# A change to a kernel

A Trainium2 kernel in Tile for eight cores. Each change is traced through the code before it is run; then its result is given, and at the end why.

## The inputs

From the reference program:

~~~python
D_MODEL = 1024
BATCH = 1
SEQ = 512
DEPTH = 2
DA_HEADS = 4
DA_QK_DIM = 64
DA_V_DIM = 2 * DA_QK_DIM
RET_HEADS = 4
RET_QK_DIM = 64
RET_V_DIM = 64
RET_CHUNK = 128
SC_WIDTH = 256
SC_GROUPS = 4
CONV_W = 3
D_FF = 2816
REL_BUCKETS = 32
REL_MAX_DIST = 128
ROPE_THETA = 10000.0
Q_BLOCK = 128
EPS = 1e-6
N_BRANCH = 3
DA_QK_W = DA_HEADS * 2 * DA_QK_DIM
DA_V_W = DA_HEADS * DA_V_DIM
RET_QK_W = RET_HEADS * RET_QK_DIM
RET_V_W = RET_HEADS * RET_V_DIM
IN_SPLITS = (DA_QK_W, DA_QK_W, DA_V_W,
             RET_QK_W, RET_QK_W, RET_V_W, RET_V_W,
             SC_WIDTH, SC_WIDTH, SC_WIDTH,
             N_BRANCH * D_MODEL)
IN_WIDTH = 2 * DA_QK_W + DA_V_W + 2 * RET_QK_W + 2 * RET_V_W + 3 * SC_WIDTH + N_BRANCH * D_MODEL
kernel_name = "hybrid_gated_diffattn_retention_shortconv"
_drawn_inputs = setup_float32
def setup_float32(seed: int = 0) -> dict:
    key = jax.random.key(0)
    ks = jax.random.split(key, 24)
    f32 = jnp.float32
    nrm = lambda k, shape, s: jax.random.normal(k, shape, f32) * s
    gain = lambda k, shape: 1.0 + 0.05 * jax.random.normal(k, shape, f32)
    return {
        "x": nrm(ks[0], (BATCH, SEQ, D_MODEL), 1.0),
        "rel_bias": nrm(ks[1], (REL_BUCKETS, DA_HEADS), 0.5),
        "norm_mix_g": gain(ks[2], (DEPTH, D_MODEL)),
        "w_in": nrm(ks[3], (DEPTH, D_MODEL, IN_WIDTH), D_MODEL ** -0.5),
        "b_gate": nrm(ks[4], (DEPTH, N_BRANCH * D_MODEL), 0.02),
        "da_q_norm_g": gain(ks[5], (DEPTH, DA_QK_DIM)),
        "da_k_norm_g": gain(ks[6], (DEPTH, DA_QK_DIM)),
        "da_lambda": nrm(ks[7], (DEPTH, 4, DA_QK_DIM), 0.1),
        "da_subln_g": gain(ks[8], (DEPTH, DA_V_DIM)),
        "ret_norm_g": gain(ks[9], (DEPTH, RET_V_DIM)),
        "sc_conv_w": nrm(ks[10], (DEPTH, CONV_W, SC_WIDTH), CONV_W ** -0.5),
        "sc_conv_b": nrm(ks[11], (DEPTH, SC_WIDTH), 0.02),
        "w_branch_da": nrm(ks[12], (DEPTH, DA_V_W, D_MODEL), DA_V_W ** -0.5),
        "w_branch_ret": nrm(ks[13], (DEPTH, RET_V_W, D_MODEL), RET_V_W ** -0.5),
        "w_branch_sc": nrm(ks[14], (DEPTH, SC_WIDTH, D_MODEL), SC_WIDTH ** -0.5),
        "w_out": nrm(ks[15], (DEPTH, D_MODEL, D_MODEL), 0.5 * D_MODEL ** -0.5),
        "norm_ffn_g": gain(ks[16], (DEPTH, D_MODEL)),
        "w_ffn_in": nrm(ks[17], (DEPTH, D_MODEL, 2 * D_FF), D_MODEL ** -0.5),
        "ffn_conv_w": nrm(ks[18], (DEPTH, CONV_W, D_FF), CONV_W ** -0.5),
        "ffn_conv_b": nrm(ks[19], (DEPTH, D_FF), 0.02),
        "w_ffn_out": nrm(ks[20], (DEPTH, D_FF, D_MODEL), 0.5 * D_FF ** -0.5),
    }
def setup_float32(seed=0):
    import zlib
    import numpy as np
    out = dict(_drawn_inputs(seed))
    spreads = {}
    factors = {'b_gate': 8.0,
     'da_q_norm_g': 3.538,
     'da_k_norm_g': 3.935,
     'da_subln_g': 3.94,
     'ret_norm_g': 4.405,
     'sc_conv_b': 7.136,
     'ffn_conv_b': 7.273}
    for name, (base, spread) in spreads.items():
        noise = np.random.default_rng([zlib.crc32(name.encode()), seed]).standard_normal(out[name].shape)
        drawn = base * np.exp(spread * noise) if base else spread * noise
        out[name] = __import__('jax').numpy.asarray(drawn.astype(out[name].dtype))
    for name, factor in factors.items():
        out[name] = (out[name] * factor).astype(out[name].dtype)
    return out
def setup_inputs():
    return {k: jnp.asarray(v).astype(jnp.bfloat16) for k, v in setup_float32(0).items()}
~~~

## The kernel

This version passes the check below. Parts that the changes do not touch are left out, as marked.

~~~python
import math
import numpy as np
import ml_dtypes
import concourse.bass as bass
from concourse import mybir
G8 = [list(range(8))]
AF = mybir.ActivationFunctionType
ALU = mybir.AluOpType
AX = mybir.AxisListType
BF = mybir.dt.bfloat16
F32 = mybir.dt.float32
HF = mybir.dt.float16
S, D, FF = 512, 1024, 2816
H = 2
TH = 4 // H
RW = 16 * TH
NG = 128 // RW
CW = D // NG
JB = CW // 128
NS = TH * 128
EW = 128 // NG
VW = 32 // NG
OW = EW + 2 * VW
EPS = 1e-6
PRIO = {
# ... lines 26 to 34 left out
    "rg": ((1.71, 8.1), (0.73, 5.62)),
    "sc": ((9.43, 4.09), (9.43, 4.09)),
    "ffn": ((10.46, 10.26), (10.46, 12.22)),
    "bulk": ((4.13, 7.38), (4.13, 6.83)),
    "gates": ((15.1, 8.74), (10.69, 8.74)),
}
FT = [(0, 128), (128, 128), (256, 96)]
def input_shard_spec():
    c8 = ("core_a", "core_b", "hbm")
    return {
        "rel_bias": (None, ("core_a", "core_b")),
        "sc_conv_w": (None, None, c8),
        "sc_conv_b": (None, c8),
        "ffn_conv_w": (None, None, c8),
        "ffn_conv_b": (None, c8),
        "w_ffn_out": (None, c8, None),
    }
def _bucket(n):
    nf = np.maximum(n, 1).astype(np.float32)
    large = 16 + (np.log(nf / np.float32(16)) / np.float32(math.log(8.0)) * np.float32(16)).astype(np.int32)
    return np.where(n < 16, n, np.minimum(large, 31))
# ... lines 56 to 81 left out
def kernel(tc, ins, outs):
    nc = tc.nc
    P, SP = nc.gpsimd, nc.sync
    class InOrder:
        def __init__(self, engine):
            self.engine, self.last = engine, None
        def __getattr__(self, name):
            f = getattr(self.engine, name)
            if name in ("dma_start", "partition_id"):
                return f
            def call(*args, **kw):
                inst = f(*args, **kw)
                if self.last is not None:
                    tc.add_manual_dep(inst.ins, self.last, mybir.DependencyInfo(mybir.DependencyClass.NoSync, mybir.DependencyReason.DATA), reason="issue order")
                self.last = inst.ins.name
                return inst
            return call
    V, A, T = InOrder(nc.vector), InOrder(nc.scalar), InOrder(nc.tensor)
    pid = SP.partition_id()
    tb = {k: nc.inline_tensor(v, name="tab_" + k) for k, v in _tables().items()}
    scratch = nc.dram_tensor("toep", [128, 640], BF)
    def coll(out, in_, kind, pat, stream, **sizes):
        with tc.collective(replica_groups=G8, shared_outs=[out], sems=1, stream=stream) as cc:
            (recv,) = cc.sems
            inc = cc.remote_dma_broadcast_einops(out, in_, remote_sem=recv, sizes=sizes or None, **{kind: pat})
            cc.wait_inc(recv, inc, acquire=[out])
    from contextlib import ExitStack
    with ExitStack() as es:
        cp = es.enter_context(tc.sbuf_pool(name="const", bufs=1))
# ... lines 111 to 118 left out
        xs = ap_.tile([64, D], BF, name="xs")
# ... lines 120 to 122 left out
        xr = [ap_.tile([128, CW], F32, name=f"xr{hf}") for hf in range(H)]
        idh = cp.tile([128, 128], HF, name="idh")
        A.dma_start(out=idh[:], in_=tb["idh"][:, :])
        vr = cp.tile([32, 128], BF, name="vr")
        A.dma_start(out=vr[0:16, :], in_=ins["norm_mix_g"].rearrange("l (k p) -> (l k) p", p=128))
        A.dma_start(out=vr[16:32, :], in_=ins["norm_ffn_g"].rearrange("l (k p) -> (l k) p", p=128))
        ones = cp.tile([1, 128], BF, name="ones")
        V.memset(ones[:], 1.0)
        mhalf = cp.tile([128, 8], F32, name="mhalf")
        V.memset(mhalf[:], -0.5)
        epsc = cp.tile([128, 1], F32, name="epsc")
        V.memset(epsc[:], EPS)
        warm = cp.tile([1, 1], F32, name="warm")
        A.preload_act_table_set("natural_log_exp_and_others")
        A.activation(warm[:], epsc[0:1, :], AF.Ln)
        idn = cp.tile([128, 128], BF, name="idn")
        V.tensor_copy(idn[:], idh[:])
        sel = cp.tile([128, 128], F32, name="sel")
        gcol = cp.tile([128, 32], F32, name="gcol")
        p_ = pt.tile([128, 512], BF, tag="tr", name="p_")
# ... lines 143 to 145 left out
        cs = cp.tile([128, 4, 128], HF, name="cs")
        dec = cp.tile([128, 512], BF, name="dec")
        qr = cp.tile([4, 64], BF, name="qr")
        scr = cp.tile([8, 32], BF, name="scr")
        fcr = cp.tile([8, 352], BF, name="fcr")
        lam_r = cp.tile([128, 2, 4, 64], BF, name="lam_r")
        bg = cp.tile([1, 2, 3, 128], BF, name="bg")
        gdaf = cp.tile([128, 2, 128], BF, name="gdaf")
        gref = cp.tile([128, 2, 64], BF, name="gref")
        rb = cp.tile([33, 1], BF, name="rb")
        oh = cp.tile([33, 640], BF, name="oh")
        rbb = cp.tile([33, 128], BF, name="rbb")
        tv = cp.tile([128, 640], BF, name="tv")
        Bt = cp.tile([128, 512], BF, name="Bt")
        qcol = cp.tile([64, 4], F32, name="qcol")
        qsc = cp.tile([128, 2], F32, name="qsc")
        sccol = cp.tile([32, 8], F32, name="sccol")
        fcol = cp.tile([128, 3, 8], F32, name="fcol")
        lp = cp.tile([128, 2, 2, 64], F32, name="lp")
        ls = cp.tile([128, 2, 2], F32, name="ls")
        nlam = cp.tile([128, 2], F32, name="nlam")
        gdas = cp.tile([128, 2, EW], F32, name="gdas")
        gres = cp.tile([128, 2, 2, VW], F32, name="gres")
        def consts_dma():
            V.memset(rb[32:33, :], -1e30)
            P.dma_start(out=rb[0:32, :], in_=ins["rel_bias"][:, :])
            P.dma_start(out=oh[:], in_=tb["oh"][:, :])
            P.dma_start(out=cs[:], in_=tb["cs"][:, :, :])
            P.dma_start(out=qr[0:2, :], in_=ins["da_q_norm_g"][:, :])
            P.dma_start(out=qr[2:4, :], in_=ins["da_k_norm_g"][:, :])
            P.dma_start(out=scr[0:6, :], in_=ins["sc_conv_w"].rearrange("l k c -> (l k) c"))
            P.dma_start(out=scr[6:8, :], in_=ins["sc_conv_b"][:, :])
        def consts_attn():
            V.tensor_copy(rbb[:], rb[:, 0:1].to_broadcast([33, 128]))
            pv = pb.tile([128, 2, 512], F32, tag="big", name="pv")
# ... lines 181 to 186 left out
            p_ = pt.tile([128, 512], BF, tag="tr", name="p_")
# ... lines 188 to 191 left out
            p_ = pt.tile([128, 512], BF, tag="tr", name="p_")
            T.transpose(p_[0:32, 0:8], scr[:], idn[0:8, 0:8])
            V.tensor_copy(sccol[:], p_[0:32, 0:8])
        def late_dma():
            SP.dma_start(out=fcr[0:6, :], in_=ins["ffn_conv_w"].rearrange("l k c -> (l k) c"))
            SP.dma_start(out=fcr[6:8, :], in_=ins["ffn_conv_b"][:, :])
            SP.dma_start(out=lam_r[:], in_=ins["da_lambda"].rearrange("l f d -> (l f d)").partition_broadcast(128).rearrange("p (l f d) -> p l f d", l=2, f=4))
            SP.dma_start(out=gdaf[:], in_=ins["da_subln_g"].rearrange("l d -> (l d)").partition_broadcast(128).rearrange("p (l d) -> p l d", l=2))
            SP.dma_start(out=gref[:], in_=ins["ret_norm_g"].rearrange("l d -> (l d)").partition_broadcast(128).rearrange("p (l d) -> p l d", l=2))
            SP.dma_start(out=sel[:], in_=tb["sel"][:, :])
        def consts_late():
            for i, (c0, cn) in enumerate(FT):
                yield "T", 0.1, {"acq": "tr"}
                p_ = pt.tile([128, 512], BF, tag="tr", name="p_")
# ... lines 206 to 222 left out
        gs = [ap_.tile([128, 2 + S], BF, name=f"gs{i}") for i in range(3)]
        for i in range(3):
            V.memset(gs[i][:, 0:2], 0.0)
        cx = ap_.tile([32, 2 + S], F32, name="cx")
        V.memset(cx[:, 0:2], 0.0)
        W = {}
        loads = []
        def load(out, in_, after=None):
            inst = SP.dma_start(out=out, in_=in_)
            if after:
                tc.add_manual_dep(inst.ins, after, mybir.DependencyInfo(mybir.DependencyClass.Sync, mybir.DependencyReason.DATA), reason="exchange first")
            depth = 3 if len(loads) > 23 else 7
            if len(loads) >= depth:
                tc.add_manual_dep(inst.ins, loads[-depth], mybir.DependencyInfo(mybir.DependencyClass.Sync, mybir.DependencyReason.DATA), reason="load depth")
            loads.append(inst.ins.name)
        def load_in(l, part, half=None):
            h = pid // 2
            if part == 0 and not half:
                W["in", l] = wp.tile([128, 8, 928], BF, tag="w_in", name="w_in")
# ... lines 242 to 257 left out
        def load_mid(l, part):
            if part == 0:
                wda = wp.tile([128, NG, D], BF, tag="w_da", name="w_da")
# ... lines 261 to 263 left out
                wre = wp.tile([8 * VW, NG, D], BF, tag="w_re", name="w_re")
# ... lines 265 to 267 left out
                wsc = wp.tile([128, 2, D], BF, tag="w_sc", name="w_sc")
                s = ins["w_branch_sc"][l].rearrange("(r w p) c -> r p w c", r=8, w=2)
                for r in range(8):
                    load(out=wsc[r * 16:(r + 1) * 16], in_=s[r])
                W["da", l], W["re", l], W["sc", l] = wda, wre, wsc
            else:
                wo = wp.tile([128, NG, JB, D], BF, tag="w_o", name="w_o")
# ... lines 275 to 280 left out
        def load_ffn(l):
            wf = wp.tile([128, 8, 704], BF, tag="w_f", name="w_f")
            src = ins["w_ffn_in"][l].rearrange("(k p) c -> p k c", p=128)
            for k in range(0, 8, 4):
                load(out=wf[:, k:k + 4, 0:352], in_=src[:, k:k + 4, bass.ds(pid * 352, 352)])
                load(out=wf[:, k:k + 4, 352:704], in_=src[:, k:k + 4, bass.ds(FF + pid * 352, 352)])
            w2 = wp.tile([128, 3, D], BF, tag="w_f2", name="w_f2")
            for i, (c0, cn) in enumerate(FT):
                load(out=w2[0:cn, i, :], in_=ins["w_ffn_out"][l, c0:c0 + cn, :])
            W["f", l], W["f2", l] = wf, w2
        HOP = {"T": 0.3, "V": 0.2, "A": 0.2, "P": 0.2}
        free = {"T": 0.0, "V": 0.0, "A": 0.0, "P": 0.0}
        slots = {"big": [0.0], "at": [0.0] * 3, "mx": [0.0], "tr": [0.0] * 2}
        done = {}
        tasks = []
        def prio(kind, l, hf):
            return PRIO[kind][l][hf]
        class Task:
            def __init__(self, key, gen, prio, at=0.0):
                self.key, self.gen, self.prio = key, gen, prio
                self.ready, self.engine = at, None
                self.ask = None
                self.step()
            def step(self):
                try:
                    self.ask = next(self.gen)
                except StopIteration:
                    self.ask = None
                    done[self.key] = self.ready
        def spawn(key, gen, prio, at=0.0):
            task = Task(key, gen, prio, at)
            if task.ask is not None:
                tasks.append(task)
            after(key) if task.ask is None else None
            return task
        clock = [0.0]
        TICK = 3.413
        columns = {}
        def pe_time(start, cost):
            now, left = start, cost / 0.5128
            while left > 1e-6:
                k = int(now / TICK)
                rate = 0.5128 if columns.get(k - 1, 0.0) >= 3.06 else 0.8333
                n = min(left, ((k + 1) * TICK - now) / rate + 1e-6)
                columns[k] = columns.get(k, 0.0) + n
                now += n * rate
                left -= n
            return now
        def drive():
            while tasks:
                best = None
                for n, task in enumerate(tasks):
                    ask = task.ask
                    if ask[0] == "W":
                        if any(k not in done for k in ask[1]):
                            continue
                        est = max([task.ready] + [done[k] + ask[2] for k in ask[1]])
                    else:
                        est = task.ready + (HOP[ask[0]] if ask[0] != task.engine else 0.0)
                        est = max(est, free[ask[0]])
                        if len(ask) > 2 and "acq" in ask[2]:
                            have = slots[ask[2]["acq"]]
                            if not have:
                                continue
                            est = max(est, min(have) + HOP["T"])
                    k = (est, task.prio, n)
                    if best is None or k < best[0]:
                        best = (k, task)
                (est, _, _), task = best
                ask = task.ask
                clock[0] = est
                if ask[0] == "W":
                    task.ready, task.engine = est, None
                    task.step()
                else:
                    opt = ask[2] if len(ask) > 2 else {}
                    if "acq" in opt:
                        have = slots[opt["acq"]]
                        have.remove(min(have))
                    end = pe_time(est, ask[1]) if ask[0] == "T" else est + ask[1]
                    free[ask[0]] = end
                    task.ready, task.engine = end, ask[0]
                    if "rel" in opt:
                        slots[opt["rel"]].append(end)
                    task.step()
                if task.ask is None:
                    tasks.remove(task)
                    after(task.key)
        hT = {}
        got = {}
        kv = {}
        frs = {}
        def gather(hf, hs, key):
            ht = ap_.tile([128, 8 * TH, 8, 16], HF, tag=f"hT{key}{hf}", name=f"hT{key}{hf}")
            with tc.collective(replica_groups=G8, shared_outs=[ht[:]], sems=2, stream=f"h{hf}") as cc:
                incs = []
                for recv, m in zip(cc.sems, (0, 4 * TH)):
                    incs.append(cc.remote_dma_broadcast_einops(ht[:, m:m + 4 * TH], hs[:, m:m + 4 * TH], remote_sem=recv, repeat="R p m a -> S p m R a"))
                for recv, inc, m in zip(cc.sems, incs, (0, 4 * TH)):
                    cc.wait_inc(recv, inc, acquire=[ht[:, m:m + 4 * TH]])
            return ht
        def first_norm():
            junk = wk.tile([64, 512], F32, tag="junk0", bufs=1, name="junk0")
            junk2 = wk.tile([64, 512], F32, tag="junk1", bufs=1, name="junk1")
            ss = sm.tile([128, 1], F32, tag="ss", name="ss")
            sv = sm.tile([128, 1], F32, tag="sv", name="sv")
            A.activation(junk[:, 0:512], xs[:, 0:512], AF.Square, scale=1.0 / 32, accum_out=ss[0:64])
            V.scalar_tensor_tensor(junk2[:], xs[:, 512:1024], 1.0 / D, xs[:, 512:1024], ALU.mult, ALU.mult, accum_out=sv[0:64])
            V.tensor_scalar(sv[0:64], sv[0:64], EPS, None, ALU.add)
            rs = sm.tile([128, 1], F32, tag="rs", name="rs")
            A.activation(rs[0:64], ss[0:64], AF.Ln, bias=sv[0:64])
            A.activation(rs[0:64], rs[0:64], AF.Exp, scale=-0.5)
            hb = wk.tile([64, D], HF, tag="hb0", bufs=1, name="hb0")
            A.preload_act_table_set("exp_and_others")
            V.tensor_scalar(hb[:], xs[:], rs[0:64], None, ALU.mult)
            tp = pt.tile([128, 512], HF, tag="tr", name="tp0")
            for j in range(8):
                T.transpose(tp[:, j * 64:(j + 1) * 64], hb[:, j * 128:(j + 1) * 128], idh[0:64, 0:64])
            for hf in range(H):
                if hf:
                    yield
                hs = wk.tile([128, 8, RW], HF, tag="hs", name="hs")
                V.tensor_tensor(
                    hs[:], tp[:].rearrange("p (k w) -> p k w", k=8)[:, :, hf * RW:(hf + 1) * RW],
                    gcol[:, 0:8].unsqueeze(2).to_broadcast([128, 8, RW]), ALU.mult,
                )
                hT["a", 0, hf] = gather(hf, hs[:].rearrange("p k (t a) -> p (k t) a", a=16), "a")
        def norm_and_gather(l, hf, gbase, key):
            x = xr[hf]
            yield "A", 0.4
            junk = wk.tile([128, CW], F32, tag="junk", name="junk")
            ss = sm.tile([128, 1], F32, tag="ss", name="ss")
            A.activation(junk[:], x[:], AF.Square, scale=1.0 / 32, accum_out=ss[:])
            yield "T", 0.25, {"acq": "tr"}
            pm = pt.tile([128, 512], F32, tag="tr", name="pm")
            T.matmul(pm[:, 0:1], lhsT=sel[:], rhs=ss[:], start=True, stop=True)
            yield "V", 0.07, {"rel": "tr"}
            ms = sm.tile([128, 1], F32, tag="ms", name="ms")
            V.tensor_scalar(ms[:], pm[:, 0:1], EPS, None, ALU.add)
            yield "P", 0.5
            rs = sm.tile([128, 1], F32, tag="rs", name="rs")
            P.tensor_tensor(rs[:], ms[:], mhalf[:, 0:1], ALU.pow)
            yield "V", 0.27
            hb = wk.tile([128, CW], HF, tag="hb", name="hb")
            V.tensor_scalar(hb[:], x[:], rs[:], None, ALU.mult)
            yield "T", 0.2, {"acq": "tr"}
            tp = pt.tile([128, 512], HF, tag="tr", name="tp")
            for j in range(JB):
                T.transpose(tp[:, j * 128:(j + 1) * 128], hb[:, j * 128:(j + 1) * 128], idh[:])
            yield "V", 0.34, {"rel": "tr"}
            hs = wk.tile([128, 8, RW], HF, tag="hs", name="hs")
            V.tensor_tensor(
                hs[:].rearrange("p (n j) w -> p j n w", n=NG),
                tp[:, 0:JB * 128].rearrange("p (j n w) -> p j n w", j=JB, n=NG),
                gcol[:, gbase:gbase + 8].rearrange("p (n j) -> p j n", n=NG).unsqueeze(3).to_broadcast([128, JB, NG, RW]),
                ALU.mult,
            )
            hT[key, l, hf] = gather(hf, hs[:].rearrange("p k (t a) -> p (k t) a", a=16), key)
        def h_rhs(ht, k):
            return ht[:, k * TH:(k + 1) * TH].rearrange("p t r a -> p (t r a)")
        def h_lhs(ht, k, t):
            return ht[:, k * TH + t].rearrange("p r a -> p (r a)")
        def bulk(l, hf):
            if l:
                yield "W", [("add", 0, hf)], 2.2
                yield "W", [("add", 0, hf), ("ffn", 0, 1)] + ([("bulk", 1, 0)] if hf else []), 0.0
            elif hf:
                yield "W", [("bulk", 0, 0)], 0.0
            w = W["in", l]
            ht = hT["a", l, hf]
            split = (l, hf) == (0, 1)
            tags = ("mx", "at") if split else ("big", None)
            prs = []
            order = [(t, k) for t in range(TH) for k in range(8)]
            if (l, hf) == (0, 0):
                order.sort(key=lambda tk: tk[1] // 4)
            if 1:
                for t, k in order:
                    if k % 2 == 0:
                        yield "T", 0.46, ({"acq": tags[t]} if k == 0 and tags[t] else {})
                    if (t, k) == (0, 0):
                        if hf == 0:
                            kv["k", l] = ap_.tile([128, S], HF, tag="kT", name="kT")
                            kv["v", l] = ap_.tile([128, 4, 160], BF, tag="vall", name="vall")
                        osd = wk.tile([128, NG, TH, OW], BF, tag="osd", name="osd")
                        got["osd", l, hf] = osd
                        if not split:
                            pr = pb.tile([128, 2, 512], F32, tag="big", name="pr")
                            prs = [(pr[:], 0, "big")]
                    if split and k == 0:
                        pr = (pa if t else px_).tile([128, 1, 512], F32, tag=tags[t], name="pr1")
                        prs.append((pr[:], t, tags[t]))
                    T.matmul(pr[:, 0 if split else t, 0:448], lhsT=h_lhs(ht, k, t), rhs=w[:, k, 0:448], start=k == 0, stop=k == 7)
            spawn(("qk", l, hf), qk_part(l, hf, prs, osd), prio("qk", l, hf), free["T"])
            yield "T", 1.05, {"acq": "at"}
            psc = pa.tile([128, 512], F32, tag="at", name="psc")
            for k in range(8):
                T.matmul(psc[0:96, 0:NS], lhsT=w[:, k, 448:544], rhs=h_rhs(ht, k), start=k == 0, stop=k == 7)
            spawn(("sc", l, hf), sc_part(l, hf, psc), prio("sc", l, hf), free["T"])
        def gates(l, hf):
            yield "W", [("bulk", l, hf)] + ([("gates", l, 0)] if hf else []), 0.0
            if (l, hf) == (0, 0):
                yield "W", [("gate weights",)], 0.0
            w = W["in", l]
            ht = hT["a", l, hf]
            osg = wk.tile([128, NG, TH, 3 * EW], BF, tag="osg", name="osg")
            for t in range(TH):
                for k in range(8):
                    if k % 2 == 0:
                        yield "T", 0.6 if k == 0 else 0.4, ({"acq": "at"} if k == 0 else {})
                    if k == 0:
                        pg = pa.tile([128, 512], F32, tag="at", name="pg")
                        T.matmul(pg[:, 0:384], lhsT=ones[:], rhs=bg[0:1, l].rearrange("p b c -> p (b c)"), start=True, stop=False)
                    T.matmul(pg[:, 0:384], lhsT=h_lhs(ht, k, t), rhs=w[:, k, 544:928], start=False, stop=k == 7)
                spawn(("gate", l, hf, t), gate_part(l, hf, osg, pg, t), prio("gate", l, hf), free["T"])
        def gate_part(l, hf, osg, pg, t):
            yield "A", 0.4, {"rel": "at"}
            A.activation(
                osg[:, :, t, :].rearrange("p n (b c) -> p n b c", b=3),
                pg[:, 0:384].rearrange("p (b n c) -> p n b c", b=3, n=NG), AF.Tanh, scale=0.5,
            )
            if t == TH - 1:
                yield "W", [("gate", l, hf, 0)], 0.0
                org = ap_.tile([128, 8, 3 * EW], BF, tag=f"org{hf}", name=f"org{hf}")
                coll(org[:], osg[:].rearrange("p n t c -> p (n t) c"), "rearrange", "R (S a) m c -> S (m a) R c", f"g{hf}", a=16)
                got["org", l, hf] = org
        def qk_part(l, hf, prs, osd):
            vall = kv["v", l]
            parts = [(pr[:, :, 0:256].rearrange("p t (x c) -> p t x c", x=2), pr, slice(t0, t0 + TH // len(prs))) for pr, t0, _ in prs]
            k_ = len(prs)
            d = lambda full: full / k_ + 0.1 * (k_ > 1)
            sq = wk.tile([128, TH, 2, 64], F32, tag="sq", name="sq")
            for qk, pr, ts in parts:
                yield "A", d(0.27)
                A.activation(sq[:, ts], qk[:, :, :, 0:64], AF.Square, scale=0.125)
            yield "V", 0.4
            ss = sm.tile([128, TH * 2], F32, tag="qss", name="qss")
            V.reduce_sum(ss[:].rearrange("p (t x) -> p t x", x=2), sq[:], axis=AX.X)
            V.tensor_scalar(ss[:], ss[:], EPS, None, ALU.add)
            yield "P", 0.0
            rs = sm.tile([128, TH * 2], F32, tag="qrs", name="qrs")
            P.tensor_tensor(rs[:], ss[:], mhalf[:, 0:TH * 2], ALU.pow)
            rt = wk.tile([128, TH, 32], F32, tag="rt", name="rt")
            for qk, pr, ts in parts:
                yield "A", d(0.32)
                A.copy(vall[:, hf * TH + ts.start:hf * TH + ts.stop, :], pr[:, :, 256:416])
                yield "A", d(0.1)
                A.activation(rt[:, ts], pr[:, :, 416:448], AF.Tanh, scale=0.5)
            qkb = wk.tile([128, TH, 2, 128], HF, tag="qkb", name="qkb")
            ct = cs[:, hf * TH:(hf + 1) * TH, :]
            ra = wk.tile([128, TH, 2, 64], F32, tag="ra", name="ra")
            rb_ = wk.tile([128, TH, 2, 64], F32, tag="rb_", name="rb_")
            for qk, pr, ts in parts:
                n = ts.stop - ts.start
                yield "V", d(0.34)
                V.tensor_tensor(ra[:, ts], qk[:, :, :, 64:128], ct[:, ts, 0:64].unsqueeze(2).to_broadcast([128, n, 2, 64]), ALU.mult)
                yield "V", d(0.4)
                V.tensor_tensor(rb_[:, ts, :, 0:32], qk[:, :, :, 96:128], ct[:, ts, 64:96].unsqueeze(2).to_broadcast([128, n, 2, 32]), ALU.mult)
                V.tensor_tensor(rb_[:, ts, :, 32:64], qk[:, :, :, 64:96], ct[:, ts, 96:128].unsqueeze(2).to_broadcast([128, n, 2, 32]), ALU.mult)
            for qk, pr, ts in parts:
                n = ts.stop - ts.start
                yield "V", d(0.34)
                V.tensor_tensor(
                    qkb[:, ts, :, 0:64], qk[:, :, :, 0:64],
                    rs[:].rearrange("p (t x) -> p t x", x=2)[:, ts].unsqueeze(3).to_broadcast([128, n, 2, 64]), ALU.mult,
                )
            yield "V", 0.34
            V.tensor_tensor(qkb[:, :, :, 64:128], ra[:], rb_[:], ALU.add)
            got["qkb", l, hf] = qkb
            spawn(("rg", l, hf), rg_part(osd, rt, prs), prio("rg", l, hf), free["V"])
        def rg_part(osd, rt, prs):
            for pr, t0, tag in prs:
                yield "V", 0.2 / len(prs), {"rel": tag}
                for t in range(TH // len(prs)):
                    V.scalar_tensor_tensor(
                        osd[:, :, t0 + t, EW + VW:EW + 2 * VW], rt[:, t0 + t, :].rearrange("p (n e) -> p n e", n=NG), 1.0,
                        pr[:, t, 416:448].rearrange("p (n e) -> p n e", n=NG), ALU.add, ALU.mult,
                    )
        def sc_part(l, hf, psc):
            scr3 = [wk.tile([32, NS], F32, tag=f"sc{n}", name=f"sc{n}") for n in range(3)]
            for n in (1, 2, 0):
                yield "A", 0.27, ({} if n else {"rel": "at"})
                A.copy(scr3[n][:], psc[n * 32:(n + 1) * 32, 0:NS])
            yield "V", 0.34
            o0 = hf * NS
            V.tensor_tensor(cx[:, 2 + o0:2 + o0 + NS], scr3[2][:], scr3[1][:], ALU.mult)
            yield "A", 0.27
            sy = wk.tile([32, NS], F32, tag="sy", name="sy")
            wc = lambda k: sccol[:, l * 3 + k:l * 3 + k + 1]
            A.activation(sy[:], cx[:, 2 + o0:2 + o0 + NS], AF.Identity, bias=sccol[:, 6 + l:7 + l], scale=wc(2))
            yield "V", 0.4
            V.scalar_tensor_tensor(sy[:], cx[:, 1 + o0:1 + o0 + NS], wc(1), sy[:], ALU.mult, ALU.add)
            yield "V", 0.4
            V.scalar_tensor_tensor(sy[:], cx[:, o0:o0 + NS], wc(0), sy[:], ALU.mult, ALU.add)
            yield "V", 0.4
            scs = wk.tile([32, 8, RW], BF, tag="scs", name="scs")
            for t in range(TH):
                V.tensor_tensor(
                    scs[:, :, t * 16:(t + 1) * 16],
                    scr3[0][:, t * 128:(t + 1) * 128].rearrange("p (s a) -> p s a", a=16),
                    sy[:, t * 128:(t + 1) * 128].rearrange("p (s a) -> p s a", a=16), ALU.mult,
                )
            scT = ap_.tile([128, 2, RW], BF, tag=f"scT{hf}", name=f"scT{hf}")
            coll(scT[:], scs[:], "rearrange", "R (w p) S c -> S (R p) w c", f"s{hf}", w=2)
            got["scT", l, hf] = scT
        def att(l, hf):
            yield "W", [("qk", l, hf)] + ([("kT", l, 0)] if hf else []), 0.0
            osd, qkb = got["osd", l, hf], got["qkb", l, hf]
            kT, vall = kv["k", l], kv["v", l]
            yield "T", 0.27, {"acq": "tr"}
            tq = pt.tile([128, 512], HF, tag="tr", name="tq")
            for x in range(2):
                for t in range(TH):
                    T.transpose(tq[:, x * NS + t * 128:x * NS + (t + 1) * 128], qkb[:, t, x, :], idh[:])
            yield "V", 0.26
            qT = wk.tile([128, NS], HF, tag="qT", name="qT")
            V.tensor_scalar(qT[:], tq[:, 0:NS], qsc[:, l:l + 1], None, ALU.mult)
            yield "A", 0.26, {"rel": "tr"}
            A.copy(kT[:, hf * NS:(hf + 1) * NS], tq[:, NS:2 * NS])
            done["kT", l, hf] = free["A"]
            rl = sm.tile([128, TH], F32, tag="rl", name="rl")
            po = {}
            for t in range(TH):
                spawn(("soft", l, hf, t), soft(l, hf, t, qT, kT, vall, rl, osd), prio("soft", l, hf), max(free["V"], free["A"]))
            rT = wk.tile([128, 4, NS], BF, tag="rT", name="rT")
            for j in range((hf + 1) * TH):
                t0 = max(0, j - hf * TH)
                n = NS - t0 * 128
                f0 = (hf * TH + t0 - j) * 128
                yield "T", n * 0.00052, {"acq": "at"}
                ps = pa.tile([128, 512], F32, tag="at", name="psr")
                T.matmul(ps[:, 0:n], lhsT=kT[64:128, j * 128:(j + 1) * 128], rhs=qT[64:128, t0 * 128:NS], start=True, stop=True)
                yield "V", 0.34 if n > 128 else 0.2, {"rel": "at"}
                V.tensor_tensor(rT[:, j, t0 * 128:NS], ps[:, 0:n], dec[:, f0:f0 + n], ALU.mult)
            yield "T", 0.1 + 0.1 * hf, {"acq": "at"}
            po = pa.tile([128, TH, 32], F32, tag="at", name="por")
            for t in range(TH):
                i = hf * TH + t
                for j in range(i + 1):
                    T.matmul(po[:, t, :], lhsT=rT[:, j, t * 128:(t + 1) * 128], rhs=vall[:, j, 128:160], start=j == 0, stop=j == i)
            yield "A", 0.15, {"rel": "at"}
            for t in range(TH):
                A.copy(osd[:, :, t, EW:EW + VW], po[:, t, :].rearrange("p (n e) -> p n e", n=NG))
            yield "W", [("soft", l, hf, 0), ("soft", l, hf, 1), ("rg", l, hf)], 0.0
            orx = ap_.tile([128, 8, OW], BF, tag=f"orx{hf}", name=f"orx{hf}")
            coll(orx[:], osd[:].rearrange("p n t c -> p (n t) c"), "rearrange", "R (S a) m c -> S (m a) R c", f"o{hf}", a=16)
            got["orx", l, hf] = orx
        def soft(l, hf, t, qT, kT, vall, rl, osd):
            i = hf * TH + t
            nk = (i + 1) * 128
            yield "T", 0.13 * (i + 1), {"acq": "at"}
            ps = pa.tile([128, 512], F32, tag="at", name="ps")
            T.matmul(ps[:, 0:nk], lhsT=idn[:], rhs=Bt[:, 512 - nk:512], start=True, stop=False)
            T.matmul(ps[:, 0:nk], lhsT=qT[0:64, t * 128:(t + 1) * 128], rhs=kT[0:64, 0:nk], start=False, stop=True)
            yield "V", 0.1 + 0.12 * (i + 1)
            nm = sm.tile([128, 1], F32, tag="nm", bufs=6, name="nm")
            V.tensor_reduce(nm[:], ps[:, 0:nk], axis=AX.X, op=ALU.max, negate=True)
            yield "A", 0.3 + 0.09 * (i + 1), {"rel": "at"}
            pe = wk.tile([128, 512], HF, tag="pe", bufs=4, name="pe")
            A.activation(pe[:, 0:nk], ps[:, 0:nk], AF.Exp, bias=nm[:], accum_out=rl[:, t:t + 1])
            yield "T", 0.07 * (i + 1), {"acq": "tr"}
            tp = pt.tile([128, 512], HF, tag="tr", name="tpe")
            for j in range(i + 1):
                T.transpose(tp[:, j * 128:(j + 1) * 128], pe[:, j * 128:(j + 1) * 128], idh[:])
            e = "V" if t == 0 else "A"
            yield e, 0.08 + 0.09 * (i + 1), {"rel": "tr"}
            pT = wk.tile([128, 512], HF, tag="pT", bufs=4, name="pT")
            if t == 0:
                V.tensor_copy(pT[:, 0:nk], tp[:, 0:nk])
            else:
                A.copy(pT[:, 0:nk], tp[:, 0:nk])
            yield "V", 0.06
            V.reciprocal(rl[:, t:t + 1], rl[:, t:t + 1])
            yield "T", 0.07 * (i + 1), {"acq": "at"}
            po = pa.tile([128, 128], F32, tag="at", name="po")
            for j in range(i + 1):
                T.matmul(po[:], lhsT=pT[:, j * 128:(j + 1) * 128], rhs=vall[:, j, 0:128], start=j == 0, stop=j == i)
            yield "V", 0.14, {"rel": "at"}
            V.tensor_scalar(osd[:, :, t, 0:EW], po[:].rearrange("p (n e) -> p n e", n=NG), rl[:, t:t + 1], None, ALU.mult)
        def mix(l, hf):
            yield "W", [("att", l, hf)], 1.8
            yield "W", [("late",)], 0.0
            orx = got["orx", l, hf]
            yield "A", 0.16
            o5 = orx[:].rearrange("p (h m) c -> p h m c", m=2)
            sr = wk.tile([128, 8, VW], F32, tag="osr", name="osr")
            A.activation(sr[:], orx[:, :, EW:EW + VW], AF.Square, scale=0.125)
            yield "V", 0.27
            a = wk.tile([128, 4, EW], F32, tag="oa", name="oa")
            V.scalar_tensor_tensor(a[:], o5[:, :, 1, 0:EW], nlam[:, l:l + 1], o5[:, :, 0, 0:EW], ALU.mult, ALU.add)
            yield "A", 0.2
            sq = wk.tile([128, 4, EW], F32, tag="osq", name="osq")
            ss = sm.tile([128, 8], F32, tag="oss", name="oss")
# ... lines 674 to 678 left out
            pm = pt.tile([128, 512], F32, tag="tr", name="pm2")
            T.matmul(pm[:, 0:8], lhsT=sel[:], rhs=ss[:], start=True, stop=True)
            yield "V", 0.07, {"rel": "tr"}
            ms = sm.tile([128, 8], F32, tag="oms", name="oms")
            V.tensor_scalar(ms[:], pm[:, 0:8], EPS, None, ALU.add)
            yield "P", 0.0
            rs = sm.tile([128, 8], F32, tag="ors", name="ors")
            P.tensor_tensor(rs[:], ms[:], mhalf[:], ALU.pow)
            powered = free["P"] + 1.65
            yield "V", 0.5
            V.tensor_tensor(a[:], a[:], gdas[:, l, :].unsqueeze(1).to_broadcast([128, 4, EW]), ALU.mult)
            rg = wk.tile([128, 4, 2 * VW], F32, tag="org", name="org")
# ... lines 691 to 694 left out
            V.tensor_tensor(rg[:].rearrange("p h (m c) -> p (h m) c", m=2), rg[:].rearrange("p h (m c) -> p (h m) c", m=2), orx[:, :, EW + VW:EW + 2 * VW], ALU.mult)
            done["pow", l, hf] = powered
            yield "W", [("pow", l, hf)], 0.0
            yield "W", [("sc", l, hf), ("gate", l, hf, 1)], 2.3
            yield "V", 0.34
            an = wk.tile([128, 4, EW], HF, tag="oan", name="oan")
            V.tensor_tensor(an[:], a[:], rs[:, 0:4].unsqueeze(2).to_broadcast([128, 4, EW]), ALU.mult)
            rn = wk.tile([128, 4, 2 * VW], HF, tag="orn", name="orn")
            V.tensor_tensor(rn[:], rg[:], rs[:, 4:8].unsqueeze(2).to_broadcast([128, 4, 2 * VW]), ALU.mult)
            yield "T", 0.2, {"acq": "tr"}
            tp = pt.tile([128, 512], HF, tag="tr", name="tpo")
            T.transpose(tp[:, 0:128], an[:].rearrange("p h e -> p (h e)"), idh[:])
            T.transpose(tp[0:8 * VW, 128:256], rn[:].rearrange("p h e -> p (h e)"), idh[:])
            def wsel(w, k, n):
                return w[:, k, :].rearrange("p (r n c) -> p n r c", n=NG, c=EW)[:, n]
            yield "V", 0.14
            oT = wk.tile([128, 2, 128], HF, tag="oT", name="oT")
            V.tensor_copy(oT[:, 0, :], tp[:, 0:128])
            A.copy(oT[0:8 * VW, 1, :], tp[0:8 * VW, 128:256])
            slots["tr"].append(free["V"])
            free["A"] = max(free["A"], free["V"]) + 0.1
            yield "T", 0.4, {"acq": "tr"}
            scT = got["scT", l, hf]
            z2 = pt.tile([128, 512], F32, tag="tr", name="z2")
            for k in range(2):
                for n in range(NG):
                    T.matmul(z2[n * RW:(n + 1) * RW, 0:CW], lhsT=scT[:, k, :], rhs=wsel(W["sc", l], k, n), start=k == 0, stop=k == 1)
            gt = got["org", l, hf][:].rearrange("p r (b c) -> p r b c", b=3)
            y = [wk.tile([128, CW], HF, tag=f"y{b}", name=f"y{b}") for b in range(3)]
# ... lines 724 to 728 left out
            zz = px_.tile([128, 2, 256], F32, tag="mx", name="zz")
# ... lines 730 to 744 left out
            tp = pt.tile([128, 512], F32, tag="tr", name="tpy")
# ... lines 746 to 749 left out
            yT = wk.tile([128, JB, 128], BF, tag="yT", name="yT")
            V.tensor_copy(yT[:].rearrange("p j w -> p (j w)"), tp[:, 0:JB * 128])
            yield "T", 1.2, {"acq": "mx"}
            px = px_.tile([128, 512], F32, tag="mx", name="px")
# ... lines 754 to 761 left out
            V.scalar_tensor_tensor(xr[hf][:], px[:, 0:CW], 0.5, xr[hf][:], ALU.mult, ALU.add)
            yield from norm_and_gather(l, hf, 16 + l * 8, "b")
        def ffn(l, hf):
            yield "W", [("mix", l, hf)], 2.2
            yield "W", [("gates", l, 1)] + ([("ffn", l, 0)] if hf else []), 0.0
            wf, w2 = W["f", l], W["f2", l]
            ht = hT["b", l, hf]
            aT = wk.tile([128, 3, NS], BF, tag="aT", name="aT")
            for i, (c0, cn) in enumerate(FT):
                gu = []
                for x, base in ((0, 0), (1, 352)):
                    for k in range(8):
                        if k % 4 == 0:
                            yield "T", 0.53, ({"acq": "at"} if k == 0 else {})
                        if k == 0:
                            pu = pa.tile([128, 512], F32, tag="at", name=f"gu{x}")
                            gu.append(pu)
                        T.matmul(pu[0:cn, 0:NS], lhsT=wf[:, k, base + c0:base + c0 + cn], rhs=h_rhs(ht, k), start=k == 0, stop=k == 7)
                    if x == 0:
                        box = {}
                        spawn(("conv", l, hf, i), conv(l, hf, i, gu[0], box), prio("conv", l, hf), free["T"])
                spawn(("act", l, hf, i), swish(l, hf, i, gu[1], box, aT), prio("act", l, hf), free["T"])
            yield "W", [("act", l, hf, 1)], 0.0
            fs = wk.tile([128, NG, TH, CW], BF, tag="fs", name="fs")
            pfs = []
            def out_mm(t, x, i):
                c0, cn = FT[i]
                T.matmul(pfs[t * 2 + x], lhsT=aT[0:cn, i, t * 128:(t + 1) * 128], rhs=w2[0:cn, i, x * 512:(x + 1) * 512], start=i == 0, stop=i == 2)
            for t in range(TH):
                for x in range(2):
                    yield "T", 0.53, {"acq": "at" if t else "big"} if (t or not x) else {}
                    if t == 0 and x == 0:
                        pf = pb.tile([128, 2, 512], F32, tag="big", name="pf")
                        pf0 = pf[:]
                    if t == 1:
                        pf = pa.tile([128, 512], F32, tag="at", name="pfx")
                    pfs.append(pf[:] if t else pf[:, x, :])
                    out_mm(t, x, 0)
                    out_mm(t, x, 1)
            yield "W", [("act", l, hf, 2)], 0.0
            for t in range(TH):
                for x in range(2):
                    yield "T", 0.27
                    out_mm(t, x, 2)
                    if t:
                        spawn(("pf", l, hf, x), evac(fs, pfs[2 + x], x), prio("pf", l, hf), free["T"])
                    elif x:
                        spawn(("pf", l, hf, 2), evac(fs, pf0, 2), prio("pf", l, hf), free["T"])
            yield "W", [("pf", l, hf, x) for x in range(3)], 0.0
            fr = ap_.tile([128, 8, CW], BF, tag=f"fr{hf}", name=f"fr{hf}")
            coll(fr[:], fs[:].rearrange("p n t c -> p (n t) c"), "rearrange", "R (S a) m c -> S (m a) R c", f"f{hf}", a=16)
            frs[hf] = fr
        def evac(fs, pf, x):
            h2 = NG // 2
            if x == 2:
                yield "V", 1.13, {"rel": "big"}
                V.tensor_copy(fs[:, :, 0, :], pf.rearrange("p x (n c) -> p (x n) c", n=h2))
            else:
                yield "A", 0.5, {"rel": "at"}
                A.copy(fs[:, x * h2:(x + 1) * h2, 1, :], pf.rearrange("p (n c) -> p n c", n=h2))
        def conv(l, hf, i, gu, box):
            cn = FT[i][1]
            o0 = hf * NS
            g = gs[i]
            fc = lambda k: fcol[0:cn, i, l * 3 + k:l * 3 + k + 1]
            yield "A", 0.27
            A.copy(g[0:cn, 2 + o0:2 + o0 + NS], gu[0:cn, 0:NS])
            yield "A", 0.4, {"rel": "at"}
            cv = wk.tile([128, NS], F32, tag="cv", name="cv")
            box["cv"] = cv
            A.activation(cv[0:cn, :], gu[0:cn, 0:NS], AF.Identity, bias=fcol[0:cn, i, 6 + l:7 + l], scale=fc(2))
            yield "V", 0.34
            V.scalar_tensor_tensor(cv[0:cn, :], g[0:cn, 1 + o0:1 + o0 + NS], fc(1), cv[0:cn, :], ALU.mult, ALU.add)
            yield "V", 0.34
            V.scalar_tensor_tensor(cv[0:cn, :], g[0:cn, o0:o0 + NS], fc(0), cv[0:cn, :], ALU.mult, ALU.add)
            yield "A", 0.3
            th = wk.tile([128, NS], F32, tag="th", name="th")
            A.activation(th[0:cn, :], cv[0:cn, :], AF.Tanh)
            yield "V", 0.34
            V.scalar_tensor_tensor(th[0:cn, :], th[0:cn, :], 1.0, cv[0:cn, :], ALU.add, ALU.mult)
            box["th"] = th
        def swish(l, hf, i, gu, box, aT):
            cn = FT[i][1]
            yield "W", [("conv", l, hf, i)], 0.0
            yield "V", 0.34, {"rel": "at"}
            V.tensor_tensor(aT[0:cn, i, :], gu[0:cn, 0:NS], box["th"][0:cn, :], ALU.mult)
        def ffn_add(l, hf):
            yield "W", [("ffn", l, hf)], 3.3
            fr = frs[hf]
            yield "T", 1.05, {"acq": "mx"}
            px = px_.tile([128, 512], F32, tag="mx", name="pxf")
            for r in range(8):
                T.matmul(px[:, 0:CW], lhsT=idn[:], rhs=fr[:, r, :], start=r == 0, stop=r == 7)
            yield "V", 0.34, {"rel": "mx"}
            if l == 0:
                V.tensor_tensor(xr[hf][:], px[:, 0:CW], xr[hf][:], ALU.add)
                yield from norm_and_gather(1, hf, 8, "a")
            else:
                final(hf, px)
        o7 = outs[0][0].rearrange("(t p) (n c) -> t p n c", t=4, n=NG)
        def final(hf, px):
            xo = wk.tile([128, CW], BF, tag="xo", name="xo")
            V.tensor_tensor(xo[:], px[:, 0:CW], xr[hf][:], ALU.add)
            fin = ap_.tile([128, 8, CW], BF, tag=f"fr{hf}", name=f"fin{hf}")
            h2 = NG // 2
            with tc.collective(replica_groups=G8, shared_outs=[fin[:]], sems=2, stream=f"f{hf}") as cc:
                incs = []
                for x, recv in enumerate(cc.sems):
                    incs.append(cc.remote_dma_broadcast_einops(
                        fin[:, x * h2 * TH:(x + 1) * h2 * TH], xo[x * 64:(x + 1) * 64], remote_sem=recv, sizes=dict(a=16), repeat="R (m a) c -> S (R a) m c"))
                for x, (recv, inc) in enumerate(zip(cc.sems, incs)):
                    cc.wait_inc(recv, inc, acquire=[fin[:, x * h2 * TH:(x + 1) * h2 * TH]])
            for x in range(2):
                for t in range(TH):
                    (A if t else SP).dma_start(
                        out=o7[hf * TH + t, :, x * h2:(x + 1) * h2],
                        in_=fin[:, x * h2 * TH:(x + 1) * h2 * TH].rearrange("p (n t) c -> t p n c", t=TH)[t],
                    )
        def load_rows():
            for hf in range(H):
                px = px_.tile([128, 512], F32, tag="mx", name="px0")
                for n in range(NG):
                    T.matmul(px[n * RW:(n + 1) * RW, 0:CW], lhsT=idn[0:64, hf * RW:(hf + 1) * RW], rhs=xs[:, n * CW:(n + 1) * CW], start=True, stop=True)
                V.tensor_copy(xr[hf][:], px[:, 0:CW])
        def after(key):
            if key == ("bulk", 0, 0):
                load_mid(0, 0)
                load_mid(0, 1)
                load_ffn(0)
                spawn(("late",), consts_late(), 3.5, 14.0)
            elif key == ("gates", 0, 1):
                load_in(1, 0)
                load_in(1, 1)
            elif key == ("mix", 0, 1):
                load_mid(1, 0)
                load_mid(1, 1)
            elif key == ("ffn", 0, 1):
                load_ffn(1)
        consts_dma()
        load_in(0, 0, 0)
        norm = first_norm()
        next(norm)
        load_in(0, 0, 4)
        SP.dma_start(out=bg[0:1], in_=ins["b_gate"].rearrange("l (b s c) -> s l b c", b=3, s=8)[bass.ds(pid, 1)])
        load_in(0, 1)
        SP.dma_start(out=dec[:], in_=tb["dec"][bass.ds(pid // 2, 1)])
        consts_attn()
        load_rows()
        next(norm, None)
        late_dma()
        for l in range(2):
            for hf in range(H):
                spawn(("bulk", l, hf), bulk(l, hf), prio("bulk", l, hf))
                spawn(("gates", l, hf), gates(l, hf), prio("gates", l, hf))
                spawn(("att", l, hf), att(l, hf), prio("att", l, hf))
                spawn(("mix", l, hf), mix(l, hf), prio("mix", l, hf))
                spawn(("ffn", l, hf), ffn(l, hf), prio("ffn", l, hf))
                spawn(("add", l, hf), ffn_add(l, hf), prio("add", l, hf))
        done["gate weights",] = 11.0
        drive()
~~~

## The check

Each version is built for the chip and then run in the instruction-level simulator with its race detector on. The run must end, and the outputs must be finite and agree with the reference within bounds. A version can fail by a data race, a semaphore race, a deadlock, NaN or inf, wrong values, a read of memory that it has not written, or a refusal by the build. The simulator fills memory that was never written with NaN and refuses most reads of bytes that still belong to an earlier tile. Tile gives a tile its slot at its first write; tiles of one tag take their slots in the order in which the code first writes them, while other ready work may be reordered; a deadlock over slots is found when the kernel is built. The race detector takes semaphore waits and drains, with what follows from them, as order. Queue order serves between TensorE's matmuls and transposes, except in the row-tile case below; on another engine it does not order a compute instruction's write after an earlier compute instruction's read, whatever the distance. It also counts as data races, when nothing orders them, two engines on one PSUM bank and 32-partition quadrant, reads included; two matmuls from different row tiles of one tiling mode into one bank and quadrant; and two Pool instructions in which different Q7 cores both read or both write the same 16 partitions, the cores being counted from each operand's start partition. A wait on an engine's compute instruction covers its earlier compute instructions. Most reads of SBUF or PSUM bytes last written under another tensor's name are refused, padding included.

## Change 1, to the kernel above

~~~diff
--- before.py
+++ after.py
@@ -472,6 +472,14 @@
                         prs.append((pr[:], t, tags[t]))
                     T.matmul(pr[:, 0 if split else t, 0:448], lhsT=h_lhs(ht, k, t), rhs=w[:, k, 0:448], start=k == 0, stop=k == 7)
             spawn(("qk", l, hf), qk_part(l, hf, prs, osd), prio("qk", l, hf), free["T"])
+            if (l, hf) == (0, 0):
+                spawn(("psc", 0, 0), psc_part(l, hf), prio("sc", l, hf), free["T"])
+            else:
+                yield from psc_part(l, hf)
+        def psc_part(l, hf):
+            w, ht = W["in", l], hT["a", l, hf]
+            if (l, hf) == (0, 0):
+                yield "W", [("psc weights",), ("bulk", 0, 1)], 0.0
             yield "T", 1.05, {"acq": "at"}
             psc = pa.tile([128, 512], F32, tag="at", name="psc")
             for k in range(8):
@@ -918,4 +926,5 @@
                 spawn(("ffn", l, hf), ffn(l, hf), prio("ffn", l, hf))
                 spawn(("add", l, hf), ffn_add(l, hf), prio("add", l, hf))
         done["gate weights",] = 11.0
+        done["psc weights",] = 7.0
         drive()
~~~

### Trace

1. The diff, in order.
 - Hunk 1: in `bulk`, the code after the `("qk", l, hf)` spawn becomes `psc_part`. For (0,0) it is spawned as task `("psc", 0, 0)` with priority `prio("sc", 0, 0)` = 9.43. For the other three it runs inline. The (0,0) task waits on `("psc weights",)` and `("bulk", 0, 1)`. It touches tag "at", `psc[0:96, 0:256]`, `w[:, k, 448:544]` and `hT["a", 0, 0]`, and it moves the `sc_part` spawn of (0,0).
 - Hunk 2: `done["psc weights",] = 7.0`, a bookkeeping time.

2. Names. `psc_part` reads `W["in", l]` and `hT["a", l, hf]`, both set before `bulk` uses them. Shapes are unchanged: 96 × 256 fp32 is 1 KiB per partition, within one bank. The matmul operands are the same slices. Nothing new is illegal.

3. Can `drive` be left with a task that never runs? `("bulk", 0, 1)` waits only on `("bulk", 0, 0)`, which now completes after its spawns without needing psc. After that `("psc", 0, 0)` can run, and `("sc", 0, 0)` follows. `mix(0, 0)` waits on `("sc", 0, 0)`, which does arrive. No cycle among the keys.

4. Slots. "at" has three entries. `bulk(0, 1)` takes one for its second half and one for psc, and later V and A steps release both. The late (0,0) psc takes one and `sc_part` releases it through `{"rel": "at"}`. The bookkeeping balances.

5. `after(("bulk", 0, 0))` now fires before the psc matmuls of (0,0) are written. It calls `load_mid(0, ...)` and `load_ffn(0)`, which write other weight tags, not "w_in". The next w_in load comes at `("gates", 0, 1)`, which waits on `("bulk", 0, 1)`. If that load's code were written before the psc reads, `W["in", 0]` would still keep its slot until those reads are done, and the load could have to wait for them. But psc becomes ready as soon as `("bulk", 0, 1)` is done, while both gate tasks still owe dozens of T steps, so that is remote.

6. What carries data between the two `sc_part` calls? The tile `cx` = [32, 514] is shared. Its only other write is `V.memset(cx[:, 0:2], 0.0)`. With hf = 0, o0 = 0 and the product writes `cx[:, 2:258]`. With hf = 1, o0 = 256 and the product writes `cx[:, 258:514]`. The hf = 1 taps then read `cx[:, 1 + o0:1 + o0 + NS]` = 257:513 and `cx[:, o0:o0 + NS]` = 256:512. Columns 256 and 257 belong to the hf = 0 product. Before the change, psc of (0,0) ended before `bulk(0, 1)` could begin, so that product was written long before. No `W` line in `sc_part` makes hf = 1 wait for hf = 0.

7. Which comes first in code order now? Let E be the end of the (0,1) psc step on T.
 - `("sc", 0, 1)` is spawned with ready time E. Uncontended: A copies from E+0.2 to E+1.01, product on V from E+1.21 to E+1.55, Identity on A from E+1.75 to E+2.02, first tap on V at about E+2.22.
 - `("psc", 0, 0)` is released at E. T starts at E+0.3 and ends at E+1.35. Its `sc_part` copies run from E+1.55 to about E+2.36, and its product on V comes at about E+2.56 at the earliest.
 The read of column 257 is therefore written before its writer.

8. Could contention reverse that? Ties go to the smaller priority number: sc (0,1) has 4.09 and sc (0,0) has 9.43. On A the (0,1) Identity beats the (0,0) copies at equal time, and the same holds on V. The delayed task also needs T and an "at" slot against attention work. The printed margin is 0.34, and contention mostly widens it. A V backlog that holds back the (0,1) product could narrow it, since some priorities are not printed.

9. Does Tile repair the order? It derives dependencies from traced accesses, and `InOrder` adds edges in code order on V. A read traced before its writer has no producer there; the later product becomes a write after that read. Columns 256 and 257 of layer 0 thus hold no written bytes when the tap reads them. The simulator has NaN there, which would go through `sy` and `scs` into the broadcast `scT`.

10. Tags sc0 to sc2, sy and scs now have two users close together. The default `bufs` of `wk` is in left-out lines, so a slot stall is not judged.

11. Weighing. The build-side bookkeeping closes. The first fault is in step 7: the short-convolution tap of (0,1) reads `cx` columns 256 and 257 before `sc_part(0, 0)` writes them. It is likely rather than certain, because the generated order depends on modelled times. The forecast is a failure as a read of memory never written, with NaN as its visible effect.

Verdict before the run: it reads memory that it has not written, or goes out of bounds (chance of passing: 9 in 100).

### Result

The version read memory that it had not written, or went out of bounds.

~~~text
concourse.bass_interp.WorkerFailure: Worker process crashed during simulation: 1 (exit code 1), 2 (exit code 1), 3 (exit code 1), 4 (exit code 1), 5 (exit code 1), 6 (exit code 1), 7 (exit code 1), 8 (exit code 1)
Worker 1 raised RuntimeError: Attempt to read data for sbuf tensor cx_180 (id: 44) accessed memory that's partially uninitialized
(The other workers' errors are in this exception's `raised`, and on stderr.)
~~~

## Trying a fix

Step 7 found this fault: `cx_180` is the tile `cx`, and the partly uninitialized read is the (0,1) tap of columns 257:513, traced before `sc_part(0, 0)` writes 2:258. The repair needs a real key between the halves; ordering before psc (0,1) also avoids parking its slots.

~~~diff
--- before.py
+++ after.py
@@ -473,6 +473,6 @@
                     T.matmul(pr[:, 0 if split else t, 0:448], lhsT=h_lhs(ht, k, t), rhs=w[:, k, 0:448], start=k == 0, stop=k == 7)
             spawn(("qk", l, hf), qk_part(l, hf, prs, osd), prio("qk", l, hf), free["T"])
-            if (l, hf) == (0, 0):
-                spawn(("psc", 0, 0), psc_part(l, hf), prio("sc", l, hf), free["T"])
+            if l == 0:
+                spawn(("psc", 0, hf), psc_part(l, hf), prio("sc", l, hf), free["T"])
             else:
                 yield from psc_part(l, hf)
@@ -481,4 +481,6 @@
             if (l, hf) == (0, 0):
                 yield "W", [("psc weights",), ("bulk", 0, 1)], 0.0
+            elif l == 0:
+                yield "W", [("sc", 0, 0)], 0.0
             yield "T", 1.05, {"acq": "at"}
             psc = pa.tile([128, 512], F32, tag="at", name="psc")
~~~

`("bulk", 0, 1)` no longer contains its psc, so psc (0,0) can follow it, and psc (0,1) starts only after `("sc", 0, 0)`, with columns 256 and 257 written. The keys form no cycle, and no slot is held during the new wait. The remaining risk is the reshuffled order: another ordering that rested on modelled times, or a `w_in` reload traced before the late psc. Both look small. Chance of passing: 85 in 100.

The patched version passed the check.

The run confirms that tracing psc of (0,1) after `("sc", 0, 0)` cures the fault; it was not run on a chip. It adds more order than needed: half 1's taps need only half 0's product, yet its psc is now traced only after all of `sc_part(0, 0)`. The postponed psc of (0,0) is kept. A wait in half 1's `sc_part` after its own product, on a key that half 0's `sc_part` sets once its product is traced, would be narrower. No key puts the two late psc tasks before the `load_in(1, ...)` calls, so that order still rests on modelled times, and the `bufs` of the pool of "w_in" is in left-out lines.

## Why change 1 failed

Two things decide: `drive` fixes the trace order, and Tile derives dependencies from accesses already traced. Nothing in `sc_part` tied half 1 to half 0. Before the change, psc of (0,0) preceded all of `bulk(0, 1)`, which waits on `("bulk", 0, 0)`.

On a chip (not run) the taps would read stale bytes and give wrong convolution values at half 1's first two positions.

The trace in hindsight. The forecast was right. Steps 6, 7 and 9 decided it, and they hold on the columns, the order of the two tasks and the missing producer.

Step 5 is false in "both gate tasks still owe dozens of T steps": `gates` yields four T steps for each of two `t`, 8 per task and 16 for both.

Step 7's times hold only for each task alone, with a margin of 0.34 between half 1's tap near E+2.22 and half 0's product near E+2.56. Under `drive` the two tasks meet on A. With the trace's T times, half 0's first copy holds A from E+1.55 to E+1.82, and half 1's Identity then wins the tie. With no other task in the way, the tap moves to E+2.29 and half 0's product to E+2.83 at the earliest, a margin of at least 0.54. Step 8's "contention mostly widens it" was a guess, since some priorities are unprinted; the result settles that the read did come first.

Step 11 is false in "with NaN as its visible effect", and step 9's path of NaN into `scT` was not taken: the simulator refused the read of `cx` itself. Step 10's doubt about `bufs` rested on left-out lines, and the patched version does not test it, because its half 1 starts only after half 0's `sc_part` is traced.

To carry over. When a task is postponed in a generator-driven Tile kernel, list every shared tile it writes and check that each reader in another task is traced after that write, which a key ensures whatever the modelled times are, since a read traced before its writer gets no dependency on it.
